# A change to a kernel

A Trainium2 kernel in raw Bass. Each change is traced through the code before it is run; then its result is given, and at the end why.

## The inputs

From the reference program:

~~~python
D_MODEL = 1024
BATCH = 1
SEQ = 512
DEPTH = 2
CHUNK = 64
CONV_W = 4
BR_W = 512
N_BRANCH = 3
DN_HEADS = 4
DN_DK = 128
DN_DV = 128
LRU_W = BR_W
LRU_BLOCKS = 8
LRU_BLK = LRU_W // LRU_BLOCKS
LRU_C = 8.0
LA_HEADS = 8
LA_HD = 64
LA_PAST = 8
LA_BAND = (LA_PAST + 1) * CHUNK
REL_CLIP = 128
MEM_LEN = 256
XA_HEADS = 4
XA_HD = D_MODEL // XA_HEADS
D_FF = 2816
ALPHA = (2 * DEPTH) ** 0.25
BETA = (8 * DEPTH) ** -0.25
LN_EPS = 1e-5
NORM_EPS = 1e-6
NEG_INF = -1e30
SPLITS = (DN_HEADS * DN_DK, DN_HEADS * DN_DK, DN_HEADS * DN_DV, DN_HEADS * DN_DV,
          DN_HEADS, DN_HEADS, LRU_W, LRU_W, LA_HEADS * LA_HD, LA_HEADS * LA_HD,
          LA_HEADS * LA_HD, N_BRANCH * D_MODEL)
N_IN = sum(SPLITS)
kernel_name = "hybrid_deltanet_rglru_chunkattn_deepnorm"
~~~

The reference program's inputs, by name, type and shape:

~~~text
x: float32 [1, 512, 1024]
mem: float32 [1, 256, 1024]
ln_g: float32 [2, 4, 1024]
ln_b: float32 [2, 4, 1024]
ffn_w12: float32 [2, 2, 1024, 5632]
ffn_w3: float32 [2, 2, 2816, 1024]
mix_w_in: float32 [2, 1024, 7688]
dn_conv_w: float32 [2, 4, 1536]
dn_a_log: float32 [2, 4]
dn_dt_bias: float32 [2, 4]
dn_norm_w: float32 [2, 128]
lru_conv_w: float32 [2, 4, 512]
lru_conv_b: float32 [2, 512]
lru_gate_w: float32 [2, 2, 8, 64, 64]
lru_gate_b: float32 [2, 2, 512]
lru_lambda: float32 [2, 512]
la_rel_bias: float32 [2, 8, 257]
w_branch: float32 [2, 3, 512, 1024]
mix_w_out: float32 [2, 1024, 1024]
xa_wq: float32 [2, 1024, 1024]
xa_wkv: float32 [2, 1024, 2048]
xa_wo: float32 [2, 1024, 1024]
~~~

## The kernel

This version passes the check below. Parts that the changes do not touch are left out, as marked.

~~~python
from contextlib import ExitStack
import numpy as np
import concourse.bass as bass
from concourse import mybir
F32 = mybir.dt.float32
F32R = mybir.dt.float32r
ALU = mybir.AluOpType
ACT = mybir.ActivationFunctionType
AX = mybir.AxisListType
P = 128
DEPTH = 2
SEQ = 512
# ... lines 13 to 19 left out
HA = 8
HDA = 64
# ... lines 22 to 24 left out
HN = 4
CH = SEQ // P
REL = 128
ALPHA = (2 * DEPTH) ** 0.25
LN_EPS = 1e-5
# ... lines 30 to 35 stand in the diff
PHASES = [("ffn_up0", 2 * KF, 2 * KF), ("ffn_down0", KD, 3 * KD), ("att_qk", 2 * KB, 2 * KB),
          ("att_v", CH, CH), ("lru_x", KB, KB), ("lru_g", KB, KB), ("mixer", 16 * HN, 13 * HN), ("mix_out", KD, KD), ("x_qa", 4, 4), ("mem_k", KD, KD),
# ... lines 38 to 44 left out
def mixer_tiles():
    tiles, unit = [], 0
    def add(kind, a, b, at=0, ends=True):
# ... lines 48 to 78 left out
    return tiles
MIXER = mixer_tiles()
MIXER_A = [sum(k[0] != "up" for k in MIXER[:t + 1]) for t in range(len(MIXER))]
MIXER_D = [sum(k[0] == "up" for k in MIXER[:t + 1]) for t in range(len(MIXER))]
INDEX = {k[:3]: t for t, k in enumerate(MIXER)}
# ... lines 84 to 90 stand in the diff
FILL |= {f"q{s}": 1 for s in range(1, LEVELS - 1)} | {f"qt{LEVELS - 1}": 1}
FILL |= {f"{x}{c}": 1 for x in "vo" for c in range(CH)}
# ... lines 93 to 95 left out
def filled_before(h, step):
    at = DN_PE.index((h, step))
    return min(FILL_END, 4 * PARTS[0] + FILL_LRU + sum(parts_before(*x) for x in DN_PE[:at + 1]))
def parts_before(h, step):
    return FILL_AHEAD.get((h, step), FILL.get(step, 0) if (h, step) in CORE else 0)
# ... lines 101 to 110 left out
P_LNG, P_LNB = 0, 4 * KD
# ... lines 112 to 128 left out
C_ID, C_CAUSAL, C_FLIP, C_LEVEL = 0, P, 2 * P, 3 * P
# ... lines 130 to 156 left out
        self.sem, self.per_layer, self.start = handle, per_layer, start
# ... lines 158 to 161 left out
        self.sem, self.steps, self.next, self.start = handle, steps, 0, start
        self.place = {step: n for n, step in enumerate(steps)}
        assert len(self.place) == len(steps)
    def after(self, layer, *step):
        return layer * len(self.steps) + (self.start + self.place[step] + 1)
    def before(self, layer):
        return layer * len(self.steps) + self.start
    def done(self, ins, *step):
        assert self.steps[self.next % len(self.steps)] == step, (step, self.steps[self.next % len(self.steps)])
        self.next += 1
        return ins.then_inc(self.sem, 1)
class Chain:
    def __init__(self, eng, handle):
        self.eng, self.sem, self.n = eng, handle, 0
# ... lines 176 to 179 left out
def delta_steps(ahead, beside, core, tail, end):
    steps = [x for s in range(LEVELS) for x in beside(s, 0, -1)] + ahead(0)
    for h in range(HN):
        steps += core(h, lambda s: beside(s, h + 1, h - 1))
        steps += tail(h, ahead(h + 1))
    return steps + end(HN - 1)
# ... lines 186 to 193 stand in the diff
        steps += (only(h - 1, "o_spread") if s == LEVELS - 1 else []) + only(h, f"p{s}") + beside(s) + (only(h, f"q{s}") if s < LEVELS - 1 else []) + only(h, f"qt{s}")
    return steps
def pe_tail(h, ahead):
    return (only(h, "w") + ahead[:1] + only(h, "v0", "o0", "s0", "v1", "o1", "s1") + ahead[1:]
# ... lines 198 to 204 stand in the diff
    return only(h, "w") + only(h - 1, "y_hi") + ahead + only(h, "o", "o_sq")
def dve_ahead(h):
    return only(h + 1, "conv1" if h else "conv0")
# ... lines 208 to 216 stand in the diff
    for s in range(1, LEVELS):
        steps += only(h, f"c{s + 1}") if s < LEVELS - 1 else []
        steps += (beside(s) if s not in DVE_LATE else []) + (only(h, f"n{s}") if s < LEVELS - 1 else []) + only(h, f"t{s}")
        steps += beside(s) if s in DVE_LATE else []
    return steps
# ... lines 222 to 231 stand in the diff
                  | {4 * p + 24: ("g_gate", p, 0) for p in range(KB)})
# ... lines 233 to 241 left out
def trunk(nc, xT, memT, stream, par_d, ba_w_d, gate_w_d, table_d, const_d, ext_d, outT):
    with ExitStack() as ctx:
        def sem(name):
            return ctx.enter_context(nc.semaphore(name))
        def sb(name, shape, dt=F32, scope=ctx):
            return scope.enter_context(nc.sbuf_tensor(name, shape, dt))
# ... lines 248 to 251 left out
        wh = sb("wh", [P, SLOTS, UNIT], F32R)
# ... lines 253 to 264 stand in the diff
        stat = sb("stat", [P, 5, CH])
# ... lines 266 to 270 left out
        with ExitStack() as mix:
            ych = sb("ych", [P, 2 * KB, SEQ], F32R, mix)
            with ExitStack() as lru_w:
                gate_w = sb("gate_w", [P, 2, KB, P], F32, lru_w)
            ycl = sb("ycl", [P, 2 * KB, SEQ], F32R, mix)
# ... lines 276 to 283 stand in the diff
                aq = sb("aq", [P, KB, SEQ], F32, att)
                ak = sb("ak", [P, KB, SEQ], F32, att)
                av = sb("av", [P, CH, BRW], F32, att)
                bias = sb("bias", [P, HA, 2 * P], F32, att)
# ... lines 288 to 298 left out
            with ExitStack() as dn:
                yah = sb("yah", [P, KB, SEQ], F32R, dn)
                yal = sb("yal", [P, KB, SEQ], F32R, dn)
                with ExitStack() as heads:
                    dt_ = sb("decay", [P, CH, P], F32, heads)
                    mt = sb("mt", [P, CH, P], F32, heads)
                    qk = sb("qk", [P, CH, P], F32, heads)
                    kg = sb("kg", [P, CH, P], F32, heads)
                    kd = sb("kd", [P, CH, P], F32, heads)
                    vk = sb("vk", [P, CH, P], F32, heads)
# ... lines 309 to 313 left out
                    vn = sb("vn", [P, P], F32, heads)
# ... lines 315 to 333 left out
        ident = const[:, C_ID:C_ID + P]
# ... lines 335 to 346 left out
        consts_set, waited_apart = sem("consts_set"), sem("waited_apart")
# ... lines 348 to 378 left out
        dn_pe, dn_act, dn_dve = (StepSignal(sem(n), steps) for n, steps in (("dn_pe", DN_PE), ("dn_act", DN_ACT), ("dn_dve", DN_DVE)))
# ... lines 380 to 388 left out
        aux = ctx.enter_context(nc.psum_tensor("aux", [P, 4, SEQ], F32))
        B4, B5, B6, B7 = (aux[:, n, :] for n in range(4))
# ... lines 391 to 398 left out
        def tiles(bank):
            bank = bank[:, :]
            return bank.rearrange("p (c m) -> p c m", c=CH)
# ... lines 402 to 424 left out
        def _(pool):
            pool.dma_start(const[:, :], const_d).then_inc(const_loaded, 16)
            pool.memset(ones[:, :], 1.0).then_inc(consts_set, 1)
            pool.memset(mean_w[:, :], 1.0 / DM).then_inc(consts_set, 1)
            pool.memset(eps_rms[:, :], NORM_EPS).then_inc(consts_set, 1)
# ... lines 430 to 435 stand in the diff
                pool.tensor_scalar(wh[:, s, :], raw[:, s, :], 1.0, 0.0, ALU.mult, ALU.add).then_inc(hi_step, 1)
# ... lines 437 to 455 left out
        def _(pe):
            def mm(out, w, x, start=True, stop=True):
                return pe.matmul(out, w, x, start=start, stop=stop, skip_group_check=True)
# ... lines 459 to 485 left out
            def simple_tile(l, name, n, ready=None, cols=slice(0, SEQ), rhs=of_x, i=0):
                free_bank(l, name, i * 4 + (n - 3))
                unit_here(l, i * 4 + (UNIT0[name] + n))
                unit(acc[:, n % 4, cols], n % SLOTS, range(KD), 0, rhs, True, True, ready).then_inc(acc_ready.sem, 1)
# ... lines 490 to 628 left out
            def attention(l):
# ... lines 630 to 656 left out
                for m in range(4):
                    mm(aux[:, m, :], flip, bias[:, 2 * m:2 * m + 2, :]).then_inc(bias_flipped.sem, 1)
# ... lines 659 to 712 left out
            def rg_lru(l):
                pe.wait_ge(lru_dve.sem, lru_dve.after(l, f"conv{KB - 1}"))
                pe.wait_ge(mix_par_loaded[0], l * 16 + 16)
                for p in range(KB):
                    if p >= 2:
                        pe.wait_ge(lru_dve.sem, lru_dve.after(l, f"xi{p - 2}"))
                    for g in range(2):
                        mm(aux[:, 2 * (p % 2) + g, :], gate_w[:, g, p, :], lc[:, p, :]).then_inc(lru_gates.sem, 1)
# ... lines 721 to 760 left out
            def delta(l):
                def dve(h, step):
                    pe.wait_ge(dn_dve.sem, dn_dve.after(l, h, step))
                def act(h, step):
                    pe.wait_ge(dn_act.sem, dn_act.after(l, h, step))
# ... lines 766 to 776 stand in the diff
                    return last
                def squares_summed(p):
                    act(p, "o_sq")
                    done(columns(2, lr[:, p, :]), p, "rms_cols")
                def beside(s, n, p):
                    if s == 1 and n < HN:
                        if n:
                            dve(n - 1, "qk")
# ... lines 785 to 811 stand in the diff
                    if n:
                        act(n - 1, "w")
                    for c in range(CH):
                        tok = slice(c * P, (c + 1) * P)
                        last = mm(tiles(B4)[:, c, :], k[:, tok], k[:, tok])
                    done(last, n, "kk")
                def keys_turned(n):
                    filled(n, "k_turned")
                    dve(n, "m")
                    for c in range(CH):
                        last = pe.transpose(tiles(B4)[:, c, :], dc2[n % 2][:, 1, c * P:(c + 1) * P], ident)
# ... lines 823 to 829 stand in the diff
                    filled(h, "v_turned")
                    if h:
                        dve(h - 1, "v3")
                    dve(h, "silu2")
                    for c in range(CH):
                        last = pe.transpose(tiles(B6)[:, c, :], dc[:, 2, c * P:(c + 1) * P], ident)
                    done(last, h, "v_turned")
# ... lines 837 to 843 stand in the diff
                    done(last, h, "kq")
                    filled(h, "inv0_turned")
                    dve(h, "t0")
                    act(h, "kg")
                    dve(h, "kd")
                    for c in range(CH):
                        last = pe.transpose(tiles(B4)[:, c, :], tt[:, c, :], ident)
                    done(last, h, "inv0_turned")
# ... lines 852 to 861 stand in the diff
                        if s > 1:
                            dve(h, f"n{s - 1}")
                        for c in range(CH):
                            last = mm(tiles(B4)[:, c, :], tiles(tmp[1])[:, c, :], tiles(tmp[0])[:, c, :])
# ... lines 866 to 880 left out
                    filled(h, "w")
                    dve(h, f"t{LEVELS - 1}")
                    for c in range(CH):
# ... lines 884 to 890 stand in the diff
                        if c:
# ... lines 892 to 894 left out
                        o = B6[:, 0:P]
                        last = mm(o, tt[:, c, :], vk[:, c, :], True, c == 0)
                        if c:
# ... lines 898 to 907 stand in the diff
                            mm(o, state[:, :], dc[:, 0, c * P:(c + 1) * P], True, False)
                        done(mm(o, vn[:, :], qk[:, c, :], c == 0, True), h, f"o{c}")
                        if c < CH - 1:
                            done(mm(B7[:, 0:P], kd[:, c, :], vn[:, :]), h, f"s{c}")
                        if c == 1 and h + 1 < HN:
                            keys_turned(h + 1)
            def delta_end(l):
                fill(l, parts_before(HN - 1, "rms_cols"))
                pe.wait_ge(dn_act.sem, dn_act.after(l, HN - 1, "o_sq"))
                for c in range(CH):
# ... lines 918 to 926 stand in the diff
                fill(l, len(mixer))
                wait_apart(pe, dn_dve.sem, dn_dve.after(l, HN - 1, "y_lo"))
# ... lines 929 to 1035 left out
                    last.then_inc(acc_ready.sem, 1)
                split_tiles(l, "x_out", 2, lambda d: [(UNIT0["x_out"] + d, k, k, None) for k in range(KD)])
# ... lines 1038 to 1044 stand in the diff
                ffn(l, 0, 0)
                attention(l)
# ... lines 1047 to 1060 left out
        def _(act):
            chain = Chain(act, act_step)
            def fn(out, in_, func, **kw):
                return act.activation(out, in_, func, **kw)
            def tile_ready(l, name, n):
                act.wait_ge(acc_ready.sem, acc_ready.at(l, TILE0[name] + 1) + n)
            def ffn_inner(l, which):
                up = f"ffn_up{which}"
                with act.Fori(0, KF // 2) as i:
                    for m in range(2):
                        tile_ready(l, up, i * 4 + 2 * m)
                        act.wait_ge(freed_d.sem, freed_d.at(l, FREE_D[up] + 2 * m) + i * 4)
                        fn(tmp[0][:, :], acc[:, 2 * m, :], ACT.Tanh, scale=0.5).then_inc(silu_th.sem, 1)
                        act.wait_ge(freed_d.sem, freed_d.at(l, FREE_D[up] + 2 * m + 2) + i * 4)
                        fn(hh[:, i * 2 + m, :], tmp[2][:, :], ACT.Copy).then_inc(inner_hi.sem, 1)
# ... lines 1076 to 1091 left out
            def layer_norm(l, norm, square, loads=None):
# ... lines 1093 to 1096 left out
                def row(d, half):
# ... lines 1098 to 1100 left out
                    affine.done(fn(xf[:, d, t], xf[:, d, t], ACT.Identity, scale=par[:, P_LNG + c:P_LNG + c + 1],
                                   bias=par[:, P_LNB + c:P_LNB + c + 1]), norm, half, d)
# ... lines 1103 to 1120 left out
            def attention(l):
                for n in range(2 * KB):
                    tile_ready(l, "att_qk", n)
                    dst, scale = (aq[:, n, :], HDA ** -0.5) if n < KB else (ak[:, n - KB, :], 1.0)
                    fn(dst, acc[:, n % 4, :], ACT.Copy, scale=scale).then_inc(freed_a.sem, 1)
                    if n == KB - 1:
                        delta_rows(l)
                for t in range(CH):
                    tile_ready(l, "att_v", t)
                    fn(av[:, t, :], acc[:, t, :], ACT.Copy).then_inc(freed_a.sem, 1)
                act.wait_ge(lam_arg.sem, lam_arg.at(l, 1))
                fn(lam[:, 2, :], lam[:, 1, :], ACT.Exp, scale=-1.0).then_inc(lam_exp.sem, 1)
                act.wait_ge(cols_ready.sem, cols_ready.at(l, 1))
                fn(cols[:, 2, :, :], cols[:, 0, :, :], ACT.Exp).then_inc(cols_exp.sem, 1)
                for m in range(2):
                    act.wait_ge(bias_flipped.sem, bias_flipped.at(l, m + 3))
                    fn(bias[:, 2 * m + 4:2 * m + 6, :], aux[:, m + 2, :].rearrange("p (h k) -> p h k", h=2),
                       ACT.Copy).then_inc(bias_copied_late.sem, 1)
                def turned_copy(n):
# ... lines 1140 to 1142 left out
                    fn(pt[:, 0:i + 1, i * P:(i + 1) * P], tiles(aux[:, 2 + n % 2, :])[:, 0:i + 1, :],
                       ACT.Copy).then_inc(turned_out.sem, 1)
                def out_copy(pair):
                    act.wait_ge(att_out.sem, att_out.at(l, 2 * pair + 2))
                    fn(ych[:, KB + pair, :], acc[:, pair % 2, :], ACT.Copy).then_inc(yc_hi.sem, 1)
                for n in range(HA * CH):
# ... lines 1149 to 1151 left out
                    fn(s, s, ACT.Exp, bias=neg_max[:, n:n + 1], accum_out=row_sum[:, n:n + 1]).then_inc(exps.sem, 1)
# ... lines 1153 to 1161 left out
            def lru_beside(l, n):
                step, p = LRU_BESIDE_ACT.get(n, (None, None))
                if step == "x":
                    tile_ready(l, "lru_x", p)
                    fn(lx[:, p, :], acc[:, 2 + p % 2, :], ACT.Copy).then_inc(freed_a.sem, 1)
                elif step == "g_sq":
# ... lines 1168 to 1171 left out
                    fn(lg[:, p, :], acc[:, 2 + p % 2, :], ACT.Copy).then_inc(freed_a.sem, 1)
# ... lines 1173 to 1175 left out
            def rg_lru(l):
                def dve(step):
                    act.wait_ge(lru_dve.sem, lru_dve.after(l, step))
                def own(step):
                    act.wait_ge(lru_act.sem, lru_act.after(l, step))
# ... lines 1181 to 1201 left out
                for p in range(KB):
                    if p in LRU_DRAIN:
                        drain(l, LRU_DRAIN[p])
                    dve(f"y{p}")
                    done(fn(ych[:, p, :], tmp[p % 2][:, :], ACT.Copy), f"y_hi{p}")
            def delta_rows(l):
# ... lines 1208 to 1210 left out
                fn(rows[32:32 + HN, :], B7[32:32 + HN, :], ACT.Tanh, scale=0.5).then_inc(beta_th.sem, 1)
            def mixer_tile(l, t):
                kind, a, b = MIXER[t][:3]
                tile_ready(l, "mixer", t)
                if kind == "proj":
                    if a and b < 3:
                        act.wait_ge(dn_dve.sem, dn_dve.after(l, a - 1, f"conv{b}"))
                    elif a >= 2:
                        act.wait_ge(dn_dve.sem, dn_dve.after(l, a - 2, "z_gate"))
                    fn(dx[:, b, :] if b < 3 else dz[:, a % 2, :], acc[:, t % 4, :], ACT.Copy).then_inc(freed_a.sem, 1)
# ... lines 1221 to 1229 left out
                fn(gt[:, slot, :], acc[:, t % 4, :], ACT.Tanh, scale=0.5).then_inc(freed_a.sem, 1)
            drained = [KB]
            def drain(l, count):
                while drained[0] < len(MIXER) and PARTS_TO[drained[0]] <= count:
                    if MIXER[drained[0]][0] != "up":
                        mixer_tile(l, drained[0])
                    drained[0] += 1
            def delta(l):
                act.wait_ge(cols_exp.sem, cols_exp.at(l, 1))
                def dve(h, step):
                    act.wait_ge(dn_dve.sem, dn_dve.after(l, h, step))
                def pe_(h, step):
# ... lines 1242 to 1250 stand in the diff
                    dve(p, "y")
                    done(fn(yah[:, p, :], li[:, p, :], ACT.Copy), p, "y_hi")
                def beside(s, n, p):
                    dc, hc = dc2[n % 2], hc2[n % 2]
# ... lines 1255 to 1261 left out
                    if s == 2 and n < HN:
# ... lines 1263 to 1270 left out
                        done(fn(sq_sum[:, :], dc[:, 0, :], ACT.Tanh, scale=0.5), n, "th0")
                    if s == 3 and n < HN:
                        dve(n, "silu0")
# ... lines 1274 to 1283 stand in the diff
                        if p >= 0:
                            z_tanh(p)
                def keys_out(n):
                    pe_(n, "k_turned")
                    for c in range(CH):
                        last = fn(kg[:, c, :], tiles(B4)[:, c, :], ACT.Identity, scale=cols[:, 2, c, n:n + 1],
                                  bias=eps_0[:, :])
                    done(last, n, "kg")
                for s in range(LEVELS):
                    beside(s, 0, -1)
# ... lines 1294 to 1300 stand in the diff
                        pe_(h, f"p{s}")
                        done(fn(tmp[2][:, :], B4, ACT.Copy), h, f"p{s}")
                        beside(s, h + 1, h - 1)
                    pe_(h, "w")
# ... lines 1305 to 1308 left out
                        keys_out(h + 1)
# ... lines 1310 to 1317 stand in the diff
                def split(d):
                    act.wait_ge(merged.sem, merged.at(l, d + 1))
                    fn(mh[:, d, :], xf[:, d, :], ACT.Copy).then_inc(merged_hi.sem, 1)
                for d in range(0, KD, 2):
                    drain(l, PARTS_TO[INDEX["gate", 0, d + 1]])
# ... lines 1323 to 1330 left out
            def memory_split(l):
                act.wait_ge(mem_loaded, l * 16 + 16)
                fn(meh[:, :, :], mraw[:, :, :], ACT.Copy).then_inc(mem_hi.sem, 1)
            def cross_attention(l):
                def query_out(name, n, d, bank):
                    tile_ready(l, name, n)
                    fn(xq[:, d, :], acc[:, bank, :], ACT.Copy, scale=(DM // HX) ** -0.5).then_inc(freed_a.sem, 1)
                def high(n):
# ... lines 1339 to 1341 left out
                    fn(wh[:, n % SLOTS, :], raw[:, n % SLOTS, :], ACT.Copy).then_inc(hi_by_act, 1)
# ... lines 1343 to 1345 left out
                for n in range(KD):
# ... lines 1347 to 1349 left out
                    fn(xk[:, n, :], acc[:, n % 4, 0:MEM], ACT.Copy).then_inc(freed_a.sem, 1)
# ... lines 1351 to 1357 left out
                def out_copy(h):
                    for m in range(2):
                        act.wait_ge(x_att_out.sem, x_att_out.at(l, 2 * h + m + 1))
                        fn(oh[:, 2 * h + m, :], acc[:, 2 + m, :], ACT.Copy).then_inc(xo_hi.sem, 1)
                for n in range(HX * CH):
# ... lines 1363 to 1371 left out
                    if n == X_VALUES_OUT:
                        for t in range(4):
                            tile_ready(l, "mem_v", t)
                            fn(xv[:, t // 2, (t % 2) * SEQ:(t % 2 + 1) * SEQ], acc[:, t, :], ACT.Copy).then_inc(freed_a.sem, 1)
# ... lines 1376 to 1385 left out
            for half in range(2):
                act.wait_ge(x_loaded[half], 16)
                for k in range(KD):
                    fn(xh[:, k, tokens(half)], xf[:, k, tokens(half)], ACT.Copy).then_inc(x_hi.sem, 1)
# ... lines 1390 to 1416 left out
        def _(dve):
            chain = Chain(dve, dve_step)
            link = chain.link
            tt_, ts_, stt_ = dve.tensor_tensor, dve.tensor_scalar, dve.scalar_tensor_tensor
# ... lines 1421 to 1424 left out
            def ffn_inner(l, which):
                up = f"ffn_up{which}"
                with dve.Fori(0, KF // 2) as i:
                    for m in range(2):
                        j = i * 2 + m
                        dve.wait_ge(silu_th.sem, silu_th.at(l, which * KF + 1) + j)
                        stt_(tmp[1][:, :], tmp[0][:, :], 1.0, acc[:, 2 * m, :], ALU.add, ALU.mult).then_inc(freed_d.sem, 1)
                        dve.wait_ge(freed_d.sem, freed_d.at(l, FREE_D[up] + 2 * m + 1) + i * 4)
                        tile_ready(l, up, i * 4 + (2 * m + 1))
                        tt_(tmp[2][:, :], tmp[1][:, :], acc[:, 2 * m + 1, :], ALU.mult).then_inc(freed_d.sem, 1)
                        dve.wait_ge(inner_hi.sem, inner_hi.at(l, which * KF + 1) + j)
                        low(hl[:, j, :], tmp[2][:, :], hh[:, j, :]).then_inc(inner_lo.sem, 1)
            def out_projection(l, name, norm, factor, parts=False):
                def tile(d, half):
                    t = tokens(half)
                    if parts and half != 1:
                        tt_(xf[:, d, :], xh[:, d, :].bitcast(F32), xl[:, d, :].bitcast(F32), ALU.add).then_inc(x_whole.sem, 1)
# ... lines 1442 to 1527 left out
            def attention(l):
                dve.wait_ge(mix_par_loaded[2], l * 16 + 16)
                dve.tensor_copy(ext[:, 0:P - 1], ext[:, P - 1:P].broadcast_to([HA, P - 1])).then_inc(ext_padded.sem, 1)
# ... lines 1531 to 1533 left out
                for m in range(2):
                    dve.wait_ge(bias_flipped.sem, bias_flipped.at(l, m + 1))
                    dve.tensor_copy(bias[:, 2 * m:2 * m + 2, :], aux[:, m, :].rearrange("p (h k) -> p h k", h=2)).then_inc(bias_copied.sem, 1)
                dve.wait_ge(bias_copied.sem, bias_copied.at(l, 2))
                dve.wait_ge(bias_copied_late.sem, bias_copied_late.at(l, 2))
                dve.memset(bias[0:P // 2, :, 3 * P // 2:2 * P], NEG).then_inc(bias_masked.sem, 1)
                dve.wait_ge(bias_masked.sem, bias_masked.at(l, 1))
                def normalise(n):
# ... lines 1542 to 1544 left out
                    ts_(s, s, inv_sum[:, n:n + 1], None, ALU.mult).then_inc(probs.sem, 1)
# ... lines 1546 to 1548 left out
                for n in range(HA * CH):
# ... lines 1550 to 1558 left out
                    tt_(sc[:, i, near], bank[:, near], bias[:, h, (0 if i else P):2 * P], ALU.add).then_inc(biased.sem, 1)
# ... lines 1560 to 1582 left out
            def lru_rates(l):
                lam_p = par[:, P_LAM:P_LAM + KB]
                link(ts_(lam[:, 0, :], lam_p, -1.0, None, ALU.mult))
                tt_(lam[:, 1, :], lam[:, 0, :], lam_p, ALU.max).then_inc(lam_arg.sem, 1)
                link(ts_(lam[:, 6:8, :], par[:, P_GB:P_GB + 2 * KB].rearrange("p (g k) -> p g k", g=2), 0.5, None, ALU.mult))
            def lru_rates_out(l):
# ... lines 1589 to 1591 left out
                ts_(lam[:, 5, :], lam[:, 5, :], LRU_C / 2, None, ALU.mult).then_inc(lam_ready.sem, 1)
# ... lines 1593 to 1608 left out
            def rg_lru(l):
                def act_(step):
                    dve.wait_ge(lru_act.sem, lru_act.after(l, step))
                done = lru_dve.done
                def own(step):
                    dve.wait_ge(lru_dve.sem, lru_dve.after(l, step))
# ... lines 1615 to 1635 left out
            def delta_rows(l):
# ... lines 1637 to 1641 left out
                tt_(tmp[0][r, :], tmp[0][r, :], row_f, ALU.max).then_inc(row_arg.sem, 1)
# ... lines 1643 to 1651 left out
                ts_(rows[b, :], rows[b, :], 0.5, 0.5, ALU.mult, ALU.add).then_inc(rows_ready.sem, 1)
                dve.wait_ge(rows_turned.sem, rows_turned.at(l, 1))
                link(dve.tensor_copy(cols[:, 1, :, :], tiles(B6)[:, :, 32:32 + HN]))
                dve.tensor_copy(cols[:, 0, :, :], tiles(B6)[:, :, 0:HN]).then_inc(cols_ready.sem, 1)
            drained = [KB]
            def mixer_tile(l, t):
# ... lines 1658 to 1663 left out
                if r == 1:
                    stt_(xf[:, d, :], gate, 1.0, acc[:, t % 4, :], ALU.add, ALU.mult).then_inc(freed_d.sem, 1)
                    return
                stt_(gate, gate, 1.0, acc[:, t % 4, :], ALU.add, ALU.mult).then_inc(freed_d.sem, 1)
# ... lines 1668 to 1670 left out
                tt_(xf[:, d, :], xf[:, d, :], gate, ALU.add).then_inc((partial if r else merged).sem, 1)
            def drain(l, count):
                while drained[0] < len(MIXER) and PARTS_TO[drained[0]] <= count:
                    if MIXER[drained[0]][0] == "up":
                        mixer_tile(l, drained[0])
                    drained[0] += 1
# ... lines 1677 to 1679 left out
            def delta(l):
                def act_(h, step):
                    dve.wait_ge(dn_act.sem, dn_act.after(l, h, step))
                def pe_(h, step):
                    drain(l, filled_before(h, step))
                    dve.wait_ge(dn_pe.sem, dn_pe.after(l, h, step))
                def own(h, step):
                    dve.wait_ge(dn_dve.sem, dn_dve.after(l, h, step))
                done = dn_dve.done
                def wide(x):
                    return x.rearrange("p (a b) -> p a b", a=1).broadcast_to([P, CH, P])
                def silu_of(n, m):
# ... lines 1692 to 1700 stand in the diff
                    done(stt_(z, z, 1.0, dz[:, p % 2, :], ALU.add, ALU.mult), p, "z_gate")
                def head_out(p):
                    pe_(p, "o_spread")
# ... lines 1704 to 1710 left out
                def beside(s, n, p):
                    dc, hc = dc2[n % 2], hc2[n % 2]
# ... lines 1713 to 1724 left out
                    if s == 2 and n < HN:
                        act_(n, "decay_exp")
                        done(tt_(dt_[:, :, :], dt_[:, :, :], wide(causal), ALU.mult), n, "decay")
                        silu_of(n, 0)
# ... lines 1729 to 1742 stand in the diff
                        if p >= 0:
                            z_gated(p)
# ... lines 1745 to 1758 stand in the diff
                    done(tt_(tiles(tmp[1]), mt[:, :, :], level_mask(0), ALU.mult), n, "c0")
                def keys_last(n):
                    act_(n, "kg")
# ... lines 1762 to 1769 left out
                for h in range(HN):
                    dc, hc = dc2[h % 2], hc2[h % 2]
# ... lines 1772 to 1780 left out
                    for s in range(1, LEVELS):
# ... lines 1782 to 1786 left out
                        if s < LEVELS - 1:
                            pe_(h, f"q{s}")
                            done(tt_(tmp[0][:, :], tmp[0][:, :], B7, ALU.subtract), h, f"n{s}")
                        pe_(h, f"qt{s}")
                        done(tt_(tt[:, :, :], tt[:, :, :], tiles(B6), ALU.subtract), h, f"t{s}")
                        if s in DVE_LATE:
# ... lines 1793 to 1799 stand in the diff
                        if c == 0:
                            done(dve.tensor_copy(state[:, :], B7[:, 0:P]), h, "s0")
                        else:
                            act_(h, "last_exp")
                            done(stt_(state[:, :], state[:, :], hc[:, 0, c:c + 1], B7[:, 0:P], ALU.mult, ALU.add), h, f"s{c}")
                        if h + 1 < HN:
# ... lines 1806 to 1812 stand in the diff
            def merge(l):
# ... lines 1814 to 1816 left out
                for d in range(0, KD, 2):
# ... lines 1818 to 1820 left out
                    drain(l, PARTS_TO[INDEX["up", 0, d + 1]])
# ... lines 1822 to 1824 left out
            def cross_attention(l):
                def normalise(n):
                    dve.wait_ge(x_exps.sem, x_exps.at(l, n + 1))
                    link(dve.reciprocal(x_inv[:, n:n + 1], x_sum[:, n:n + 1]))
                    ts_(x_sc(n), x_sc(n), x_inv[:, n:n + 1], None, ALU.mult).then_inc(x_probs.sem, 1)
# ... lines 1830 to 1839 left out
                        out_low(n // CH - 1)
# ... lines 1841 to 1847 stand in the diff
                    dve.wait_ge(x_hi.sem, half * KD + k + 1)
# ... lines 1849 to 1869 left out
def pack(x, mem, ln_g, ln_b, ffn_w12, ffn_w3, mix_w_in, dn_conv_w, dn_a_log, dn_dt_bias, dn_norm_w, lru_conv_w,
# ... lines 1871 to 1886 left out
    q, kk, v, z, bb, aa, lx_, lg_, aq_, ak_, av_, gl = np.split(
# ... lines 1888 to 1954 left out
~~~

## The check

Each version is built for the chip and then run in the instruction-level simulator with its race detector on. The run must end, and the outputs must be finite and agree with the reference within bounds. A version can fail by a data race, a semaphore race, a deadlock, NaN or inf, wrong values, a read of memory that it has not written, or a refusal by the build. The simulator fills memory that was never written with NaN and refuses most reads of bytes that still belong to an earlier tile.

## Change 1, to the kernel above

~~~diff
--- before.py
+++ after.py
@@ -30,6 +30,8 @@
 NORM_EPS = 1e-6
 NEG = -1e30
 LRU_C = 8.0
+DK = 128
+Q_EPS = 4 * NORM_EPS * DK
 UNIT = 1024
 SLOTS = 4
 LEVELS = 7
@@ -84,7 +86,7 @@
 PART = 2
 FILL_LRU = 12
 LRU_DRAIN = {0: 20, 1: 24, 3: 28}
-FILL_AHEAD = {(0, "norm_cols"): 10, (0, "k_spread"): 4, (0, "q_spread"): 2, (0, "kk"): 2, (0, "k_turned"): 2,
+FILL_AHEAD = {(0, "kk"): 6, (0, "norm_cols"): 6, (0, "k_turned"): 6,
               (HN - 1, "rms_cols"): 2, (HN - 1, "o_spread"): 2}
 FILL = {"v_turned": 1, "kq": 1, "inv0_turned": 1, "w": 1}
 FILL |= {f"p{s}": 2 if 1 < s < LEVELS - 1 else 1 for s in range(1, LEVELS)}
@@ -186,8 +188,7 @@
 def only(h, *steps):
     return [(h, x) for x in steps] if 0 <= h < HN else []
 def pe_beside(s, n, p):
-    return {1: only(n, "decay_rows"), 4: only(p, "rms_cols") + only(n, "norm_cols"), 5: only(n, "k_spread"),
-            6: only(n, "q_spread")}.get(s, [])
+    return {1: only(n, "decay_rows"), 4: only(p, "rms_cols") + (only(0, "kk") if n == 0 else []) + only(n, "norm_cols")}.get(s, [])
 def pe_core(h, beside):
     steps = only(h, "v_turned", "kq", "inv0_turned")
     for s in range(1, LEVELS):
@@ -198,7 +199,7 @@
             + only(h, "v2", "o2", "s2", "v3", "o3"))
 def act_beside(s, n, p):
     return {1: only(n, "exp_g", "th1"), 2: only(n, "decay_exp", "kd_exp", "last_exp", "sq1", "th0"), 3: only(n, "sq0"),
-            4: [(n - 1, "std")] + only(n, "th2") + only(p, "z_th")}.get(s, [])
+            4: only(n, "v_scale") + only(p, "std") + only(n, "th2") + only(p, "z_th")}.get(s, [])
 def act_core(h, beside):
     return only(h, "vk", "inv0") + [x for s in range(1, LEVELS) for x in only(h, f"p{s}") + beside(s)]
 def act_tail(h, ahead):
@@ -208,9 +209,9 @@
 def dve_beside(s, n, p):
     return {1: only(n, "g_last", "decay_min", "kd_arg", "silu1") + (only(n, "conv0") if n > 1 else []),
             2: only(n, "decay", "silu0") + (only(n, "conv2") if n else []),
-            4: [(n - 1, "rate")] + (only(0, "conv2") if n == 0 else []),
-            5: only(n, "k_normed", "silu2") + (only(1, "conv1") if n == 0 else []) + only(p, "z_gate"),
-            6: only(p, "o_normed", "y") + only(n, "q_normed")}.get(s, [])
+            4: only(p, "o_arg") + only(n, "k_sum", "q_sum", "k_inv", "k_rate") + only(p, "rate") + (only(0, "conv2") if n == 0 else []),
+            5: only(n, "silu2") + (only(1, "conv1") if n == 0 else []) + only(p, "z_gate"),
+            6: only(p, "o_normed", "y")}.get(s, [])
 DVE_LATE = (1, 2, 4)
 def dve_core(h, beside):
     steps = only(h, "t0", "c1", "qk", "q_dec") + dve_ahead(h)
@@ -222,10 +223,10 @@
 def dve_tail(h, ahead):
     return (only(h, "v0", "s0") + ahead[:1] + only(h - 1, "y_lo") + only(h, "v1", "s1") + ahead[1:2] + only(h, "v2", "s2")
             + ahead[2:] + only(h, "v3"))
-DN_PE = delta_steps(lambda n: only(n, "kk", "k_turned"), pe_beside, pe_core, pe_tail, lambda p: only(p, "rms_cols", "o_spread"))
-DN_ACT = delta_steps(lambda n: only(n, "kg"), act_beside, act_core, act_tail, lambda p: [(HN, "std")] + only(p, "z_th", "y_hi"))
+DN_PE = delta_steps(lambda n: only(n, *(("kk",) if n else ()), "k_turned"), pe_beside, pe_core, pe_tail, lambda p: only(p, "rms_cols", "o_spread"))
+DN_ACT = delta_steps(lambda n: only(n, "kg"), act_beside, act_core, act_tail, lambda p: only(p, "std", "z_th", "y_hi"))
 DN_DVE = only(0, "conv1", "conv0") + delta_steps(lambda n: only(n, "m", "c0", "kd"), dve_beside, dve_core, dve_tail,
-                     lambda p: [(HN, "rate")] + only(p, "z_gate", "o_normed", "y", "y_lo"))
+                     lambda p: only(p, "o_arg", "rate", "z_gate", "o_normed", "y", "y_lo"))
 CORE = {x for h in range(HN) for x in pe_core(h, lambda s: []) + pe_tail(h, [])}
 LRU_BESIDE_DVE = ({4 * p + 5 + n: ("conv", p, n) for p in range(KB) for n in range(4)}
                   | {4 * p + 21 + n: ("g_arg", p, n) for p in range(KB) for n in range(2)}
@@ -253,12 +254,13 @@
         wl = sb("wl", [P, SLOTS, UNIT], F32R)
         const = sb("const", [P, CONST])
         par = sb("par", [P, PAR])
-        sb("par_fill", [P, 40])
+        sb("par_fill", [P, 39])
         tmp = [sb(f"tmp{n}", [P, SEQ]) for n in range(4)]
         y_sum = sb("y_sum", [P, SEQ])
         sq_sum = sb("sq_sum", [P, SEQ])
         ones = sb("ones", [P, P])
         mean_w = sb("mean_w", [P, P])
+        eps_q = sb("eps_q", [P, 1])
         eps_rms = sb("eps_rms", [P, 1])
         eps_l2 = sb("eps_l2", [P, 1])
         eps_0 = sb("eps_0", [P, 1])
@@ -276,8 +278,12 @@
             rows = sb("rows", [P, SEQ], F32, mix)
             cols = sb("cols", [P, 3, CH, HN], F32, mix)
             hc2 = [sb(f"hc{n}", [P, 2, CH], F32, mix) for n in range(2)]
-            rates = sb("rates", [P, 3, CH], F32, mix)
-            sb("mix_fill", [P, 8], F32, mix)
+            k_sum = sb("k_sum", [P, CH], F32, mix)
+            k_rate2 = [sb(f"k_rate{n}", [P, CH], F32, mix) for n in range(2)]
+            q_sum3 = [sb(f"q_sum{n}", [P, CH], F32, mix) for n in range(3)]
+            v_scale2 = [sb(f"v_scale{n}", [P, CH], F32, mix) for n in range(2)]
+            o_rate = sb("o_rate", [P, CH], F32, mix)
+            sb("mix_fill", [P, 16], F32, mix)
             lam = sb("lam", [P, 8, KB], F32, mix)
             nea = sb("nea", [32, 2], F32, mix)
             with ExitStack() as att:
@@ -430,6 +436,7 @@
             pool.memset(eps_l2[:, :], 4 * NORM_EPS).then_inc(consts_set, 1)
             pool.memset(eps_0[:, :], 0.0).then_inc(consts_set, 1)
             pool.memset(rms_w[:, :], 4.0 / P).then_inc(consts_set, 1)
+            pool.memset(eps_q[:, :], Q_EPS * 4 * NORM_EPS).then_inc(consts_set, 1)
             def low(s):
                 pool.tensor_tensor(wl[:, s, :], raw[:, s, :], wh[:, s, :].bitcast(F32), ALU.subtract).then_inc(unit_split, 1)
             def split(i, s, by_act):
@@ -766,11 +773,11 @@
                 def filled(h, step):
                     fill(l, parts_before(h, step))
                 done = dn_pe.done
-                def spread(n, x, step):
-                    filled(n, step)
+                def out_spread(p):
+                    filled(p, "o_spread")
                     for c in range(CH):
-                        last = mm(tiles(B5)[:, c, :], rates[:, x, c:c + 1].broadcast_to([P, P]), ident)
-                    done(last, n, step)
+                        last = mm(tiles(B5)[:, c, :], o_rate[:, c:c + 1].broadcast_to([P, P]), ident)
+                    done(last, p, "o_spread")
                 def columns(x, of):
                     for c in range(CH):
                         last = mm(B5[:, x * CH + c:x * CH + c + 1], of[:, c * P:(c + 1) * P], rms_w[:, :] if x == 2 else ones[:, 0:1])
@@ -785,27 +792,26 @@
                         done(mm(B5, ident[0:HN, n:n + 1].broadcast_to([HN, P]), rows[0:HN, :]), n, "decay_rows")
                     if s == 4:
                         if n < HN:
-                            filled(n, "norm_cols")
+                            if n:
+                                filled(n, "norm_cols")
                             act(n, "exp_g")
                             dve(n, "decay_min")
                         else:
                             dve(n - 1, "qk")
                         if p >= 0:
                             squares_summed(p)
+                        if n == 0:
+                            dve(0, "silu1")
+                            keys_by_keys(0)
                         if n < HN:
+                            if n == 0:
+                                filled(n, "norm_cols")
                             act(n, "sq1")
                             columns(0, y_sum[:, :])
                             act(n, "sq0")
                             done(columns(1, sq_sum[:, :]), n, "norm_cols")
-                    if s == 5 and n < HN:
-                        dve(n - 1, "rate")
-                        spread(n, 0, "k_spread")
-                    if s == 6 and n < HN:
-                        if p >= 0:
-                            dve(p, "o_normed")
-                        else:
-                            dve(n, "k_normed")
-                        spread(n, 1, "q_spread")
+                def columns_read(n):
+                    dve(n, "q_sum")
                 def keys_by_keys(n):
                     filled(n, "kk")
                     k = dc2[n % 2][:, 1, :]
@@ -823,7 +829,6 @@
                     done(last, n, "k_turned")
                 for s in range(LEVELS):
                     beside(s, 0, -1)
-                keys_by_keys(0)
                 keys_turned(0)
                 for h in range(HN):
                     dc, hc = dc2[h % 2], hc2[h % 2]
@@ -837,7 +842,9 @@
                     filled(h, "kq")
                     if h:
                         act(h - 1, "o_sq")
-                    dve(h, "q_normed")
+                    else:
+                        columns_read(0)
+                    dve(h, "silu0")
                     for c in range(CH):
                         tok = slice(c * P, (c + 1) * P)
                         last = mm(tiles(B5)[:, c, :], dc[:, 1, tok], dc[:, 0, tok])
@@ -852,10 +859,9 @@
                     for s in range(1, LEVELS):
                         if s == LEVELS - 1 and h:
                             if h + 1 < HN:
-                                dve(h + 1, "k_normed")
-                            else:
-                                dve(h, "rate")
-                            spread(h - 1, 2, "o_spread")
+                                columns_read(h + 1)
+                            dve(h - 1, "rate")
+                            out_spread(h - 1)
                         filled(h, f"p{s}")
                         dve(h, f"c{s}")
                         act(h, "inv0" if s == 1 else f"p{s - 1}")
@@ -884,7 +890,7 @@
                         last = mm(tiles(B4)[:, c, :], kg[:, c, :], tt[:, c, :])
                     done(last, h, "w")
                     if h + 1 < HN:
-                        dve(h + 1, "k_normed")
+                        dve(h + 1, "silu1")
                         keys_by_keys(h + 1)
                     for c in range(CH):
                         filled(h, f"v{c}")
@@ -898,10 +904,10 @@
                             last = mm(o, tiles(tmp[2])[:, c, :], state[:, :], False, True)
                         done(last, h, f"v{c}")
                         filled(h, f"o{c}")
-                        if c == 0 and h + 1 < HN:
-                            dve(h + 1, "q_normed")
-                        elif c == 0 and h:
+                        if c == 0 and h:
                             dve(h - 1, "o_normed")
+                        elif c == 0:
+                            columns_read(1)
                         dve(h, f"v{c}")
                         o = tiles(B5)[:, c, :]
                         if c:
@@ -918,9 +924,9 @@
                     last = mm(B5[:, 2 * CH + c:2 * CH + c + 1], lr[:, HN - 1, c * P:(c + 1) * P], rms_w[:, :])
                 dn_pe.done(last, HN - 1, "rms_cols")
                 fill(l, parts_before(HN - 1, "o_spread"))
-                pe.wait_ge(dn_dve.sem, dn_dve.after(l, HN, "rate"))
+                pe.wait_ge(dn_dve.sem, dn_dve.after(l, HN - 1, "rate"))
                 for c in range(CH):
-                    last = mm(tiles(B5)[:, c, :], rates[:, 2, c:c + 1].broadcast_to([P, P]), ident)
+                    last = mm(tiles(B5)[:, c, :], o_rate[:, c:c + 1].broadcast_to([P, P]), ident)
                 dn_pe.done(last, HN - 1, "o_spread")
             def merge(l):
                 delta_end(l)
@@ -1038,7 +1044,7 @@
             pe.sem_inc(att_out.sem, 1)
             pe.sem_inc(x_att_out.sem, 1)
             pe.sem_inc(unit_begun, 1)
-            pe.wait_ge(consts_set, 6)
+            pe.wait_ge(consts_set, 7)
             pe.wait_ge(const_loaded, 16)
             for l in range(DEPTH):
                 mixer_at[0] = 0
@@ -1242,9 +1248,14 @@
                     drain(l, filled_before(h, step))
                     act.wait_ge(dn_pe.sem, dn_pe.after(l, h, step))
                 done = dn_act.done
-                def roots(a, b, step):
-                    done(fn(rates[:, a:b, :], B5[:, a * CH:b * CH].rearrange("p (x c) -> p x c", c=CH), ACT.Sqrt, bias=eps_l2[:, :]),
-                         step, "std")
+                def value_scale(n):
+                    drain(l, filled_before(n, "norm_cols"))
+                    dve(n, "k_sum")
+                    done(fn(v_scale2[n % 2][:, :], k_sum[:, :], ACT.Sqrt, scale=0.25, bias=eps_0[:, :]), n, "v_scale")
+                def out_root(p):
+                    drain(l, filled_before(p, "rms_cols"))
+                    dve(p, "o_arg")
+                    done(fn(o_rate[:, :], o_rate[:, :], ACT.Sqrt, bias=eps_q[:, :]), p, "std")
                 def z_tanh(p):
                     done(fn(lr[:, p, :], dz[:, p % 2, :], ACT.Tanh, scale=0.5), p, "z_th")
                 def y_high(p):
@@ -1274,10 +1285,9 @@
                         done(fn(sq_sum[:, :], dc[:, 0, :], ACT.Square), n, "sq0")
                     if s == 4:
                         if n < HN:
-                            pe_(n, "norm_cols")
-                        else:
-                            pe_(p, "rms_cols")
-                        roots(0 if n < HN else 2, 3 if p >= 0 else 2, n - 1)
+                            value_scale(n)
+                        if p >= 0:
+                            out_root(p)
                         if n < HN:
                             dve(n, "conv2")
                             done(fn(y_sum[:, :], dc[:, 2, :], ACT.Tanh, scale=0.5), n, "th2")
@@ -1294,7 +1304,10 @@
                 keys_out(0)
                 for h in range(HN):
                     pe_(h, "v_turned")
-                    done(fn(vk[:, :, :], tiles(B6), ACT.Copy, scale=0.5), h, "vk")
+                    for c in range(CH):
+                        last = fn(vk[:, c, :], tiles(B6)[:, c, :], ACT.Identity, scale=v_scale2[h % 2][:, c:c + 1],
+                                  bias=eps_0[:, :])
+                    done(last, h, "vk")
                     pe_(h, "inv0_turned")
                     done(fn(tmp[0][:, :], B4, ACT.Copy), h, "inv0")
                     for s in range(1, LEVELS):
@@ -1310,8 +1323,7 @@
                     pe_(h, f"o{CH - 1}")
                     done(fn(li[:, h, :], B5, ACT.Copy), h, "o")
                     done(fn(lr[:, h, :], B5, ACT.Square), h, "o_sq")
-                pe_(HN - 1, "rms_cols")
-                roots(2, 3, HN)
+                out_root(HN - 1)
                 z_tanh(HN - 1)
                 y_high(HN - 1)
             def merge(l):
@@ -1692,9 +1704,21 @@
                     act_(n, f"th{m}")
                     th, x = (sq_sum, y_sum, y_sum)[m], dc2[n % 2][:, m, :]
                     done(stt_(x, th[:, :], 1.0, x, ALU.add, ALU.mult), n, f"silu{m}")
-                def inverse_roots(a, b, step):
-                    act_(step, "std")
-                    done(dve.reciprocal(rates[:, a:b, :], rates[:, a:b, :]), step, "rate")
+                def out_arg(p):
+                    pe_(p, "rms_cols")
+                    done(stt_(o_rate[:, :], q_sum3[p % 3][:, :], Q_EPS, B5[:, 2 * CH:3 * CH], ALU.mult, ALU.add), p, "o_arg")
+                def key_rate(n):
+                    pe_(n, "norm_cols")
+                    done(ts_(k_sum[:, :], B5[:, 0:CH], 4 * NORM_EPS, None, ALU.add), n, "k_sum")
+                    done(dve.tensor_copy(q_sum3[n % 3][:, :], B5[:, CH:2 * CH]), n, "q_sum")
+                    own(n, "k_sum")
+                    done(dve.reciprocal(k_rate2[n % 2][:, :], k_sum[:, :]), n, "k_inv")
+                    own(n, "k_inv")
+                    k_rate = k_rate2[n % 2].rearrange("p (c a) -> p c a", a=1)
+                    done(tt_(k_rate, k_rate, cols[:, 1, :, n:n + 1], ALU.mult), n, "k_rate")
+                def out_rate(p):
+                    act_(p, "std")
+                    done(dve.reciprocal(o_rate[:, :], o_rate[:, :]), p, "rate")
                 def z_gated(p):
                     act_(p, "z_th")
                     z = lr[:, p, :]
@@ -1729,14 +1753,16 @@
                         if n:
                             head_conv(l, n, 2)
                     if s == 4:
-                        drain(l, filled_before(n, "norm_cols") if n < HN else filled_before(p, "rms_cols"))
-                        inverse_roots(0 if n < HN else 2, 3 if p >= 0 else 2, n - 1)
+                        if p >= 0:
+                            out_arg(p)
+                        if n < HN:
+                            key_rate(n)
+                        if p >= 0:
+                            out_rate(p)
                         if n == 0:
                             head_conv(l, 0, 2)
                     if s == 5:
                         if n < HN:
-                            pe_(n, "k_spread")
-                            done(tt_(dc[:, 1, :], dc[:, 1, :], B5, ALU.mult), n, "k_normed")
                             silu_of(n, 2)
                             if n == 0:
                                 head_conv(l, 1, 1)
@@ -1745,14 +1771,12 @@
                     if s == 6:
                         if p >= 0:
                             head_out(p)
-                        if n < HN:
-                            pe_(n, "q_spread")
-                            done(stt_(dc[:, 0, :], dc[:, 0, :], float(P) ** -0.5, B5, ALU.mult, ALU.mult), n, "q_normed")
                 def keys_decayed(n):
                     own(n, "decay")
+                    own(n, "k_rate")
                     pe_(n, "kk")
                     for c in range(CH):
-                        last = stt_(mt[:, c, :], tiles(B4)[:, c, :], cols[:, 1, c, n:n + 1], dt_[:, c, :], ALU.mult, ALU.mult)
+                        last = stt_(mt[:, c, :], tiles(B4)[:, c, :], k_rate2[n % 2][:, c:c + 1], dt_[:, c, :], ALU.mult, ALU.mult)
                     done(last, n, "m")
                 def level_0(n):
                     own(n, "m")
@@ -1793,7 +1817,7 @@
                             beside(s, h + 1, h - 1)
                     for c in range(CH):
                         pe_(h, f"v{c}")
-                        done(ts_(vn[:, :], B6[:, 0:P], cols[:, 1, c, h:h + 1], None, ALU.mult), h, f"v{c}")
+                        done(ts_(vn[:, :], B6[:, 0:P], k_rate2[h % 2][:, c:c + 1], None, ALU.mult), h, f"v{c}")
                         if c == CH - 1:
                             break
                         pe_(h, f"s{c}")
@@ -1806,7 +1830,8 @@
                             (keys_decayed, level_0, keys_last)[c](h + 1)
                         if c == 0 and h:
                             y_low(h - 1)
-                inverse_roots(2, 3, HN)
+                out_arg(HN - 1)
+                out_rate(HN - 1)
                 z_gated(HN - 1)
                 head_out(HN - 1)
                 y_low(HN - 1)
@@ -1841,7 +1866,7 @@
                 normalise(HX * CH - 1)
                 out_low(HX - 1)
             dve.sem_inc(freed_d.sem, 4)
-            dve.wait_ge(consts_set, 6)
+            dve.wait_ge(consts_set, 7)
             dve.wait_ge(const_loaded, 16)
             for half in range(2):
                 for k in range(KD):
~~~

### Trace

1. The diff, in order.
 - Constants: DK and Q_EPS are added. FILL_AHEAD for head 0 changes from 10/4/2/2/2 to 6/6/6.
 - Step lists: the k/q spreads and normed steps go. v_scale, o_arg, k_sum, q_sum, k_inv and k_rate arrive, and head 0's kk moves to s=4.
 - SBUF: eps_q takes a float from par_fill. rates is replaced by k_sum, k_rate2, q_sum3, v_scale2 and o_rate, and mix_fill becomes 16.
 - Pool: a seventh memset. PE and DVE now wait for consts_set 7.
 - PE: out_spread replaces spread, the B5 waits change, and kk(0) moves.
 - ACT: value_scale and out_root replace roots, and vk gets a scale per chunk.
 - DVE: out_arg, key_rate and out_rate replace inverse_roots. m and vn use k_rate2.

2. Space. The old pair holds 12+8 = 20 floats. The new tensors hold 4+8+12+8+4+16 = 52, so the mix tensors grow by 32 floats. In floats, par_fill and eps_q cancel. The growth is small, and no total can be formed from the printed lines.

3. Algebra. Is dropping the normalisation exact? With s² = k_sum, k = s·k̂, and mt carries beta/s², so the inverse becomes S T S⁻¹. vk holds raw v (twice the true value) times sqrt(0.25·s²) = s/2, which gives s·v. vn is then u/s, and raw kd = s·k̂ restores the state update. The output lacks DK^-0.5/sqrt(q_sum+4eps). `rms_w` is 4/P, so the root needs 4·mean + 4·eps·DK·(q_sum+4eps), which equals Q_EPS·q_sum + B5 + Q_EPS·4·NORM_EPS. That is what `out_arg` and `eps_q` form. The values agree.

4. eps_q on ACT. No ACT wait on consts_set is changed. Who orders the memset before `bias=eps_q[:, :]`? out_root waits `dve(p, "o_arg")`, and DVE had passed `dve.wait_ge(consts_set, 7)`. Closed.

5. Step order against the lists, at h=1 (n=2, p=0), s=4. DVE code: out_arg(0), k_sum(2), q_sum(2), k_inv, k_rate, rate(0). The list reads the same. ACT code: v_scale(2), std(0), th2(2), z_th(0), and again the list agrees. PE code: rms_cols(0), norm_cols(2), as listed. For n=0 PE does kk(0) and then norm_cols(0), as listed, and the `ahead` lambda omits kk for head 0 only. `done` will not assert.

6. Small buffers.
 - k_sum is single. key_rate(n+1) waits for norm_cols(n+1), which waits for act sq1(n+1), later on ACT than v_scale(n).
 - q_sum3 holds heads h-1, h and h+1 in three slots, and out_arg(h-1) precedes the write for h+1.
 - v_scale2 is read by vk after v_turned, which waits for silu2, which waits for th2, which follows v_scale on ACT.
 - o_rate(p) is overwritten by out_arg(p+1) only after rms_cols(p+1), which PE issues after o_spread(p).
 - k_rate has `own` waits before its in-place multiply, and keys_decayed has `own(n, "k_rate")`.

 All are closed.

7. y_sum. ACT lost `pe_(n, "norm_cols")`; may th2 overwrite y_sum while PE sums it? value_scale waits `dve(n, "k_sum")`, and k_sum waits for norm_cols. Closed. q_dec overwriting q after kq and sq0 is likewise ordered through qk and norm_cols.

8. B4 for the moved kk(0): PE has just waited `act(n, "exp_g")`, `dve(n, "decay_min")` and `dve(0, "silu1")`, so k is complete. k_turned(0) waits for m(0) before rewriting B4. Closed for the printed users.

9. Fills. Head 0's parts ahead fall from 20 to 18, with `fill(l, len(mixer))` taking the rest at the end. The norm_cols point rises from 10 to 12 parts past the LRU stage. Whether an extra tile there waits on conv2(0), which DVE issues after key_rate(0), depends on the tile order in mixer_tiles, which is left out. No cycle can be shown from printed lines.

10. B5 (aux bank 1), reuse after the columns. kq(0) waits for q_sum(0), and o0(0) waits for q_sum(1). out_spread(h-1) waits for q_sum(h+1) and rate(h-1), where rate follows o_arg. For h≥1, o0(h) waits for o_normed(h-1), later than the column reads. Closed for these writers.

11. B5 inside s=4 itself, at h=1, n=2, p=0. PE runs `filled(n, "norm_cols")`, `act(n, "exp_g")` and `dve(n, "decay_min")`. Next comes `squares_summed(p)`, which ends with `done(columns(2, lr[:, p, :]), p, "rms_cols")` and writes B5 columns 8 to 11. Then follow `act(n, "sq1")`, `columns(0, y_sum[:, :])`, `act(n, "sq0")` and `columns(1, sq_sum[:, :])`, which write B5 columns 0 to 7 on all 128 partitions.
 DVE meanwhile runs `pe_(p, "rms_cols")` and then out_arg(0), reading `B5[:, 2 * CH:3 * CH]`.
 Does anything hold norm_cols(2) until that read ends? The PE waits in between are sq1(2) and sq0(2). ACT places those at s=2 and s=3, before v_scale(2) and std(0), the s=4 steps that depend on DVE's s=4 work. Neither ACT step depends on o_arg(0), and the fill comes before rms_cols, so it does not separate them. Nothing on PE waits for o_arg before norm_cols.
 In the other direction, out_arg waits only for rms_cols; `pe_(n, "norm_cols")` comes after it, in key_rate.

12. Was this pair ordered before? The removed ACT block ran `pe_(n, "norm_cols")` and then read columns 0 to 11 in one Sqrt, so all twelve columns were written before any read. The change splits that read and moves the rms part ahead of the norm_cols wait. Columns are disjoint and start=True clears only bits, so the data would survive in plain arithmetic. The Trainium skill, page "PSUM — Partial Sum Buffer", states that a TensorE write and a VectorE read in one bank and quadrant at once collide even at disjoint columns, and that guarding goes by bank and quadrant.

13. Other trips. h=0 has p=-1, so no out_arg runs. h=1 (n=2) and h=2 (n=3) both carry the pair, in each layer. At h=3, n=HN leaves no norm_cols, and out_spread waits for rate. The final out_arg(HN-1) meets only o_spread, which waits for rate. The unordered pair therefore appears twice per layer.

14. Weighing. Values, buffers and step order hold up, and the fill schedule rests on unprinted lines. The unordered accesses to bank B5 at h=1, s=4 of layer 0 exist on every schedule: out_arg(0) reading against norm_cols(2) writing, with no semaphore between. A race detector that counts bank conflicts should report this first, so the forecast is a data race.

Verdict before the run: it fails with a data race (chance of passing: 8 in 100).

### Result

The version passed the check.

## Why change 1 passed

A near version failed with a data race:

~~~text
PsumBankConflict: PSUM bank conflict (core 0): Activation READ(aux) and the earlier DVE READ(aux) both use PSUM bank 5, partitions 0-31, and nothing orders them: the earlier instruction is DVE instruction #437 and engine Activation is only synchronized with DVE instructions through #432.
Prior Instruction I-17087 : DVE TensorCopy out=[dt.float32@q_sum0_set:[[4, 128], [1, 4]]] in=[dt.float32@aux_set+516:[[2048, 128], [1, 4]]]  update:S[dn_dve]++1
[cut]
~~~

From that version to this one (the hunks that bear on the fault; one other is left out):

~~~diff
--- before.py
+++ after.py
@@ -813,5 +813,4 @@
                 def columns_read(n):
                     dve(n, "q_sum")
-                    act(n, "v_scale")
                 def keys_by_keys(n):
                     filled(n, "kk")
@@ -1251,7 +1250,9 @@
                 done = dn_act.done
                 def value_scale(n):
-                    pe_(n, "norm_cols")
-                    done(fn(v_scale2[n % 2][:, :], B5[:, 0:CH], ACT.Sqrt, scale=0.25, bias=eps_rms[:, :]), n, "v_scale")
+                    drain(l, filled_before(n, "norm_cols"))
+                    dve(n, "k_sum")
+                    done(fn(v_scale2[n % 2][:, :], k_sum[:, :], ACT.Sqrt, scale=0.25, bias=eps_0[:, :]), n, "v_scale")
                 def out_root(p):
+                    drain(l, filled_before(p, "rms_cols"))
                     dve(p, "o_arg")
                     done(fn(o_rate[:, :], o_rate[:, :], ACT.Sqrt, bias=eps_q[:, :]), p, "std")
@@ -1706,14 +1707,14 @@
                 def out_arg(p):
                     pe_(p, "rms_cols")
-                    done(stt_(o_rate[:, :], q_sum2[p % 2][:, :], Q_EPS, B5[:, 2 * CH:3 * CH], ALU.mult, ALU.add), p, "o_arg")
+                    done(stt_(o_rate[:, :], q_sum3[p % 3][:, :], Q_EPS, B5[:, 2 * CH:3 * CH], ALU.mult, ALU.add), p, "o_arg")
                 def key_rate(n):
                     pe_(n, "norm_cols")
                     done(ts_(k_sum[:, :], B5[:, 0:CH], 4 * NORM_EPS, None, ALU.add), n, "k_sum")
-                    done(dve.tensor_copy(q_sum2[n % 2][:, :], B5[:, CH:2 * CH]), n, "q_sum")
+                    done(dve.tensor_copy(q_sum3[n % 3][:, :], B5[:, CH:2 * CH]), n, "q_sum")
                     own(n, "k_sum")
-                    done(dve.reciprocal(k_sum[:, :], k_sum[:, :]), n, "k_inv")
+                    done(dve.reciprocal(k_rate2[n % 2][:, :], k_sum[:, :]), n, "k_inv")
                     own(n, "k_inv")
-                    done(tt_(k_rate2[n % 2].rearrange("p (c a) -> p c a", a=1), k_sum.rearrange("p (c a) -> p c a", a=1),
-                             cols[:, 1, :, n:n + 1], ALU.mult), n, "k_rate")
+                    k_rate = k_rate2[n % 2].rearrange("p (c a) -> p c a", a=1)
+                    done(tt_(k_rate, k_rate, cols[:, 1, :, n:n + 1], ALU.mult), n, "k_rate")
                 def out_rate(p):
                     act_(p, "std")
~~~

The easiest place to break is bank B5 at s=4, where the column sums are read. If ScalarE and VectorE both read them, two engines are in one bank with nothing between them.

The near version did that: `value_scale` waited `pe_(n, "norm_cols")` and read `B5[:, 0:CH]`, while DVE, after the same wait, read B5 for k_sum and q_sum. The message names the DVE TensorCopy into q_sum0 and an Activation READ(aux), likely that Sqrt, in bank 5. Activation was synchronized with DVE only through #432; the copy is #437.

Here ACT waits `dve(n, "k_sum")` and reads `k_sum[:, :]` in SBUF. `key_rate` now sends its reciprocal to `k_rate2`, so k_sum stays intact for ACT. With no ACT read of the columns left, `columns_read` needs only `dve(n, "q_sum")`.

The bank rule is shown by the message; the PSUM skill page says the same of reads against reads.

The pair feared in the trace is ordered by code. PE issues `only(h, f"p{s}") + beside(s)`, then q and qt. `DVE_LATE = (1, 2, 4)` puts DVE's s=4 work after `t4`, which waits `pe_(h, f"qt{s}")`. Both rms_cols and norm_cols precede qt4, so out_arg reads after all the column writes.

On a chip. No chip run of this version is shown, and a pass in the simulator leaves that open.

The trace in hindsight. Step 11 went wrong: "Nothing on PE waits for o_arg before norm_cols" is true, but "out_arg waits only for rms_cols" is not. It read the body of out_arg alone and never placed that call in the DVE stream. `pe_core` puts `beside(s)` before q4 and qt4. On DVE, t4 follows `pe_(h, f"qt{s}")`, and only then comes `if s in DVE_LATE:`, with 4 in the tuple. At h=1 the dn_pe count awaited for qt4 already includes norm_cols(2), and the same holds at h=2.

Steps 12 to 14 inherit the error: the split read did not lose its order, since in the DVE stream the wait for qt4 holds it, and there is no unordered pair per layer.

Step 6 checked k_sum for reuse, but did not remark that ACT's move from B5 to k_sum is what keeps ScalarE and VectorE from reading the bank together.

To carry over. When a wait is removed from a read of a shared PSUM bank, place the read in its engine's full program order and count the earlier waits there: a wait on a later step of an in-order signal covers all earlier ones. When two engines need the same PSUM sums, check whether both read the bank, since reads against reads conflict too.
